# A change to a kernel

A Trainium2 kernel in raw Bass. Each change is traced through the code before it is run; then its result is given, and at the end why.

## The inputs

From the reference program:

~~~python
D_MODEL = 1024
BATCH = 1
SEQ = 512
DEPTH = 1
DEC_BATCH = 8
DEC_SEQ = 4
PAST_LEN = 4096
PAGE_SIZE = 128
MIX_WIDTH = D_MODEL
HGRN_WIDTH = MIX_WIDTH // 2
HGRN_HEADS = 4
HGRN_HEAD_DIM = HGRN_WIDTH // HGRN_HEADS
HGRN_KEY_DIM = 128
HGRN_KEY_WIDTH = HGRN_HEADS * HGRN_KEY_DIM
CONV_DIM = MIX_WIDTH - HGRN_WIDTH
CONV_GROUPS = 8
CONV_K = 3
IN_SIZES = [HGRN_KEY_WIDTH, HGRN_KEY_WIDTH, HGRN_WIDTH, HGRN_WIDTH,
            CONV_DIM, CONV_DIM, CONV_DIM]
N_IN = sum(IN_SIZES)
N_EXPERTS = 16
N_EXPERT_GROUPS = 4
EXPERTS_PER_GROUP = N_EXPERTS // N_EXPERT_GROUPS
TOP_K = 2
EXPERT_FF = 512
CHUNK = 64
ALPHA = (2 * DEPTH) ** 0.25
BETA = (8 * DEPTH) ** -0.25
LN_EPS = 1e-5
RMS_EPS = 1e-6
kernel_name = "hgrn2_shortconv_parallel_moe_decoder_step"
_drawn_inputs = setup_inputs
def setup_inputs(seed: int = 0) -> dict:
    key = jax.random.key(seed)
    ks = jax.random.split(key, 20)
    nrm = jax.random.normal
    f32 = jnp.float32
    return {
        "x_prompt": nrm(ks[0], (BATCH, SEQ, D_MODEL), f32),
        "x_sample": nrm(ks[1], (DEC_BATCH, DEC_SEQ, D_MODEL), f32),
        "state_hgrn": 0.5 * nrm(ks[2], (DEPTH, DEC_BATCH, HGRN_HEADS, HGRN_KEY_DIM, HGRN_HEAD_DIM), f32),
        "state_conv": nrm(ks[3], (DEPTH, DEC_BATCH, CONV_K - 1, CONV_DIM), f32),
        "w_in": nrm(ks[4], (DEPTH, D_MODEL, N_IN), f32) * D_MODEL ** -0.5,
        "w_out": nrm(ks[5], (DEPTH, MIX_WIDTH, D_MODEL), f32) * (MIX_WIDTH ** -0.5 * BETA),
        "lower_bounds": nrm(ks[6], (DEPTH, HGRN_KEY_WIDTH), f32),
        "hgrn_norm_g": 1.0 + 0.02 * nrm(ks[7], (DEPTH, HGRN_WIDTH), f32),
        "conv_w": nrm(ks[8], (DEPTH, CONV_K, CONV_DIM), f32) * CONV_K ** -0.5,
        "conv_norm_g": 1.0 + 0.02 * nrm(ks[9], (DEPTH, CONV_DIM), f32),
        "ln1_g": 1.0 + 0.02 * nrm(ks[10], (DEPTH, D_MODEL), f32),
        "ln1_b": 0.02 * nrm(ks[11], (DEPTH, D_MODEL), f32),
        "ln2_g": 1.0 + 0.02 * nrm(ks[12], (DEPTH, D_MODEL), f32),
        "ln2_b": 0.02 * nrm(ks[13], (DEPTH, D_MODEL), f32),
        "w_router": nrm(ks[14], (D_MODEL, N_EXPERTS), f32) * D_MODEL ** -0.5,
        "router_bias": 0.01 * nrm(ks[15], (N_EXPERTS,), f32),
        "w_gate": nrm(ks[16], (DEPTH, N_EXPERTS, D_MODEL, EXPERT_FF), f32) * D_MODEL ** -0.5,
        "w_up": nrm(ks[17], (DEPTH, N_EXPERTS, D_MODEL, EXPERT_FF), f32) * D_MODEL ** -0.5,
        "w_down": nrm(ks[18], (DEPTH, N_EXPERTS, EXPERT_FF, D_MODEL), f32) * (EXPERT_FF ** -0.5 * BETA),
    }
def setup_inputs(seed=0):
    import zlib
    import numpy as np
    out = dict(_drawn_inputs(seed))
    spreads = {}
    factors = {'ln2_g': 8.329, 'ln2_b': 7.927, 'router_bias': 3.388, 'hgrn_norm_g': 4.1}
    for name, (base, spread) in spreads.items():
        noise = np.random.default_rng([zlib.crc32(name.encode()), seed]).standard_normal(out[name].shape)
        drawn = base * np.exp(spread * noise) if base else spread * noise
        out[name] = __import__('jax').numpy.asarray(drawn.astype(out[name].dtype))
    for name, factor in factors.items():
        out[name] = (out[name] * factor).astype(out[name].dtype)
    return out
~~~

## The kernel

This version passes the check below. Parts that the changes do not touch are left out, as marked.

~~~python
from contextlib import ExitStack
import numpy as np
import concourse.bass as bass
from concourse import mybir
F32 = mybir.dt.float32
F32R = mybir.dt.float32r
U8 = mybir.dt.uint8
I32 = mybir.dt.int32
BF16 = mybir.dt.bfloat16
U32 = mybir.dt.uint32
ALU = mybir.AluOpType
ACT = mybir.ActivationFunctionType
AX = mybir.AxisListType.X
P = 128
D = 1024
KT = D // P
SEQ, DB, DS = 512, 8, 4
NS = DB * DS
T = SEQ + NS
HT = T // 2
NTT = (T + P - 1) // P
H = 4
NC = SEQ // P
# ... lines 24 to 30 left out
E, TOPG, FF = 16, 4, 512
# ... lines 32 to 40 left out
def out_tiles():
    out = []
    for o, (kind, _) in enumerate(ORDER):
        out += [(kind, o, j) for j in range(NTT if kind in TOKEN_MAJOR else CW // P)]
    return out
TILES = out_tiles()
# ... lines 47 to 49 left out
C_ID, C_TRI, C_ONE, C_SEL, C_RST, C_SM = 0, 128, 256, 384, 416, 416 + T
C_QM = C_SM + 90
C_IO = C_QM + DB * NS
C_N = C_IO + P
SM_E16, SM_G4, SM_VAL, SM_SEQ, SM_TOK, SM_BLK = 0, 16, 20, 25, 33, 38
def constants():
# ... lines 56 to 62 left out
    t = np.arange(T)
    c[:, C_RST:C_RST + T] = np.where(t < SEQ, t % P != 0, (t - SEQ) % DS != 0)
# ... lines 65 to 70 left out
    s[:, SM_VAL:SM_VAL + NTT] = (np.arange(NTT)[None, :] * P + p[:, None]) < T
    s[:, SM_SEQ:SM_SEQ + DB] = (p[:, None] // DS) == np.arange(DB)[None, :]
    c[:, C_QM:C_QM + DB * NS] = (np.arange(NS)[None, :] // DS == np.arange(DB)[:, None]).reshape(1, -1)
# ... lines 74 to 79 left out
def build(nc, a):
    ctx = ExitStack()
# ... lines 82 to 87 stand in the diff
        FA = ctx.enter_context(nc.sbuf_tensor("FA", [P, FW], F32))
        RA = ctx.enter_context(nc.sbuf_tensor("RA", [P, 68 * 256], F32R))
# ... lines 90 to 93 left out
        bank = [ctx.enter_context(nc.psum_tensor(f"bank{i}", [P, 512], F32)) for i in range(8)]
        def fa(off, n):
            return FA[:, off:off + n]
# ... lines 97 to 100 left out
        reset = const[:, C_RST:C_RST + T]
# ... lines 102 to 106 left out
        s0_decay = fa(o_small + 88 + H * NC, DB * H)
        rt = fa(o_small + 136, 464)
        assert o_small + 600 <= 2048
        K = 256
# ... lines 111 to 116 stand in the diff
        sg = fa(A0 + NTT * 512, NTT * 512).rearrange("p (t n) -> p t n", t=NTT)
        Q0 = 68 * K
        heads = lambda off: fa(off, H * T).rearrange("p (h t) -> p h t", h=H)
        q, k, b = heads(Q0), heads(Q0 + H * T), heads(Q0 + 2 * H * T)
        Z0 = Q0 + 3 * H * T
        z = heads(Z0)
        yc = heads(Z0)
        E0 = Z0 + H * T
        ex = [heads(E0), heads(E0 + H * T)]
        AT0 = E0 + 2 * H * T
        att = fa(AT0, H * NC * P).rearrange("p (h c t) -> p h c t", h=H, c=NC)
        att_s = fa(AT0 + H * NC * P, H * NS).rearrange("p (h t) -> p h t", h=H)
        U0 = AT0 + H * NC * P + H * NS
        u = fa(U0, 4 * UW).rearrange("p (j t) -> p j t", j=4)
        sq = heads(U0)
        SQ0 = U0 + 4 * UW
        cb = fa(SQ0, 4 * 18).rearrange("p (j t) -> p j t", j=4)
        cb_out = fa(SQ0 + 72, 512)
        assert SQ0 + 72 + 512 <= FW, (SQ0 + 584, FW)
# ... lines 136 to 142 stand in the diff
        o_n = [fa(B0 + 1024, 512), fa(B0 + 1536, 512)]
        q_msk = fa(U0, H * DB * NS).rearrange("p (h b t) -> p h b t", h=H, b=DB)
        r_conv = fa(B0 + 1024, T)[0:8, :]
        xr = fa(E0, NTT * D).rearrange("p (t n) -> p t n", t=NTT)
        ln = fa(Q0, 4 * D).rearrange("p (i n) -> p i n", i=4)
        x1T = [fa(U0, 2 * D).rearrange("p (k t) -> p k t", k=KT),
               fa(B0, 2 * D).rearrange("p (k t) -> p k t", k=KT),
               fa(Z0 + 1024, KT * NS).rearrange("p (k t) -> p k t", k=KT)]
        def half(off, n):
            return fa(off, n // 2).bitcast(BF16)
        row_hot = half(B0, 2 * NTT * P).rearrange("p (s r) -> p s r", s=2 * NTT)
        off_blk = fa(B0 + 1024, 2 * NTT * NBLK).rearrange("p (s b) -> p s b", s=2 * NTT)
        in_blk = half(B0 + 1536, 2 * 2 * NTT * NBLK).rearrange("p (s i b) -> p s i b", s=2 * NTT, i=2)
        H0 = Z0 + 1024 + KT * NS
        tri_h, ones_h, iota_h, choice = half(H0, P), half(H0 + 64, P), half(H0 + 128, P), half(H0 + 192, NTT * E + E)
        row = half(H0 + 256, 2 * NTT)
# ... lines 159 to 164 stand in the diff
            fa(28 * K, NTT * D).rearrange("p (t n) -> p t n", t=NTT)
        split = [[RA[:, (8 * (2 * s + w)) * K:(8 * (2 * s + w) + 8) * K] for w in range(2)] for s in range(3)]
        xT = [RA[:, 32 * K + w * KT * T:32 * K + (w + 1) * KT * T].rearrange("p (k t) -> p k t", k=KT)
              for w in range(2)]
        xgT = [[RA[:, (48 + 8 * par + 4 * w) * K:(52 + 8 * par + 4 * w) * K].rearrange("p (k t) -> p k t", k=KT)
                for w in range(2)] for par in range(2)]
        hT = [RA[:, (64 + 2 * w) * K:(66 + 2 * w) * K].rearrange("p (k t) -> p k t", k=4) for w in range(2)]
# ... lines 172 to 184 left out
        s_cb, s_cbt, s_cbo, s_cbs = sem("conv_tail"), sem("conv_tail_t"), sem("conv_tail_out"), sem("conv_state_stored")
# ... lines 186 to 191 stand in the diff
                                             sem("conv_reciprocal"), sem("conv_scale_spread"))
# ... lines 193 to 197 left out
        s_xr, s_lnp, s_lnp2, s_wr = sem("residual_in"), sem("ln1_params_in"), sem("ln2_params_in"), sem("router_in")
# ... lines 199 to 208 left out
        m_t, m_th, m_tl = sem("moe_x_transposed"), sem("moe_xT_hi"), sem("moe_xT_lo")
        m_hi, m_lo, m_use = sem("moe_hi"), sem("moe_lo"), sem("moe_chunk_used")
# ... lines 211 to 219 left out
        act_tiles = [n for n, (kind, _, _) in enumerate(TILES) if kind not in BY_DVE]
        dve_tiles = [n for n, (kind, _, _) in enumerate(TILES) if kind in BY_DVE]
# ... lines 222 to 231 left out
        def tiles_of(o):
            return [n for n, t in enumerate(TILES) if t[1] == o]
# ... lines 234 to 236 left out
        def conv_pieces(h, pb, ps):
            us = u[:, h, 2 + SEQ:UW].rearrange("p (b t) -> p b t", b=DB)
            return [(u[:, h, 2:2 + HT], pb[:, 0:HT]), (u[:, h, 2 + HT:2 + SEQ], ps[:, 0:SEQ - HT]),
                    (us[:, :, 2:2 + DS], ps[:, SEQ - HT:HT].rearrange("p (b t) -> p b t", b=DB))]
        def x_bank(m):
            return (0, 1, 2, 3, 4, 5, 6, 7, 3, 4)[m]
        def x_place(m):
# ... lines 244 to 249 stand in the diff
            return split[s][w].rearrange("p (k n) -> p k n", k=KT)
        def tok(tt):
            return slice(tt * P, min((tt + 1) * P, T))
        NP_LEVELS = (LEVELS + 1) * H
        OV_ORDER = (0, 1, 4, 5, 2, 3)
        mv1 = rt[:, 8:8 + 2 * NTT].rearrange("p (t s) -> p t s", s=2)
        eps_rms, eps_ln = rt[:, 20:21], rt[:, 21:22]
        shift = rt[:, 128:128 + NTT]
        stats = rt[:, 24:24 + 12 * NTT].rearrange("p (t s) -> p t s", t=NTT)
        NE = NTT * E
        ra = lambda i: rt[:, 88 + i * NE:88 + (i + 1) * NE]
# ... lines 261 to 265 left out
        gw = rt[:, 408:418]
# ... lines 267 to 276 left out
        ss, root = rt[:, 88:88 + 4 * NTT], rt[:, 108:108 + 4 * NTT]
        def raw_place(n, i=0):
            return n % NRAW, 16 * (n // NRAW + 1) + 16 * (6 * RING // NRAW) * i
        def gate_count(bi):
            return 2 if isinstance(bi, int) and bi == 0 else 6 * bi + 0
        def up_count(bi):
            return 4 if isinstance(bi, int) and bi == 0 else 6 * bi + 4
        def down_count(bi):
            if isinstance(bi, int) and bi == E - 1:
# ... lines 286 to 289 left out
        def count_of(bi, j):
            if isinstance(bi, int) and bi == 0:
                return {0: 1, 1: 2, 4: 3, 5: 4}[j]
            if isinstance(bi, int) and bi == E:
# ... lines 294 to 318 left out
        def _(sp):
# ... lines 320 to 345 left out
            for c in range(2, NCH + NWO):
# ... lines 347 to 349 left out
                if c == NCH:
                    sp.wait_ge(s_fill, 16)
                    sp.dma_start(s0, a["state_hgrn"][0].rearrange("b h k v -> k b h v")).then_inc(s_s0, 16)
# ... lines 353 to 356 left out
            sp.dma_start(h_gain, a["hgrn_norm_g"].broadcast_to([P, 512])).then_inc(s_hg, 16)
# ... lines 358 to 364 left out
            for i, name in enumerate(("ln1_g", "ln1_b")):
                sp.dma_start(ln[:, i, :], a[name].broadcast_to([P, D])).then_inc(s_lnp, 16)
# ... lines 367 to 376 stand in the diff
                return w[c * 512:(c + 1) * 512, :].rearrange("(p t) n -> p (t n)", t=4)
            def d_src(e, c):
                w = a["w_down"][0][e] if isinstance(e, int) else a["w_down"][0][bass.ds(e, 1)].squeeze(0)
# ... lines 380 to 385 left out
            def moe_loads(bi, s, chunks=range(6)):
# ... lines 387 to 393 stand in the diff
            sp.wait_ge(s_lo, NCH + NWO - 2)
# ... lines 395 to 400 left out
            for tt in range(NTT):
                sp.wait_ge(s_x1, tt + 1)
# ... lines 403 to 408 stand in the diff
            load(7, source(3, 1, 0))
            moe_loads(2, 2, range(1, 6))
            with sp.Fori(0, (E - 4) // RING) as i:
                for s in range(3, 3 + RING):
# ... lines 413 to 421 stand in the diff
                        with sp.If(v < n_over):
                            e = sp.value_load(itab[0:1, bass.ds(v + 1, 1)], min_val=0, max_val=E - 1)
# ... lines 424 to 429 stand in the diff
                else:
# ... lines 431 to 437 left out
            sp.wait_ge(s_sto, 16)
            sp.wait_ge(s_stp, 16)
        @block.gpsimd
        def _(pool):
            nc.gpsimd.memset(fa(32 * K, D), 0.0).then_inc(s_zero, 1)
            pool.wait_ge(s_zero, 1)
            pool.wait_ge(s_xl, 2 * NTT)
            fill_src = fa(32 * K, D).unsqueeze(1).broadcast_to([P, NOV, D])
            pool.wait_ge(s_lo, 2)
            pool.dma_start(yg_dram[E * P:NBLK * P, :].rearrange("(b p) n -> p b n", p=P), fill_src).then_inc(s_fill, 16)
            def exponents(l):
                L, n = 1 << l, T if l < SLEVELS else SEQ
# ... lines 450 to 453 left out
                mb = mid.broadcast_to(list(bl.shape))
# ... lines 455 to 460 left out
            for (c0, c1, w) in ((0, SEQ, P), (SEQ, T, DS)):
                bv = b[:, :, c0:c1].rearrange("p h (c t) -> p h c t", t=w)
                dv = ex[0][:, :, c0:c1].rearrange("p h (c t) -> p h c t", t=w)
                last = nc.gpsimd.tensor_tensor(dv, bv[:, :, :, w - 1:w].broadcast_to(list(bv.shape)), bv, ALU.subtract)
# ... lines 465 to 467 left out
            seq_cols = const[:, C_QM:C_QM + DB * NS].rearrange("p (b t) -> p b t", b=DB)
            for h in range(H):
                last = nc.gpsimd.tensor_tensor(q_msk[:, h], q[:, h, SEQ:T].unsqueeze(1).broadcast_to([P, DB, NS]), seq_cols, ALU.mult)
            last.then_inc(s_qm, 1)
            pool.wait_ge(s_hg, 16)
            for o in (NCH - 2, NCH - 1):
                half = slice((o % 2) * CW, (o % 2) * CW + CW)
                pool.wait_ge(s_eva, act_tiles.index(tiles_of(o)[-1]) + 1)
                nc.gpsimd.tensor_tensor(sg[:, 0:4, half], sg[:, 0:4, half],
                                        h_gain[:, half].unsqueeze(1).broadcast_to([P, 4, CW]), ALU.mult)
# ... lines 478 to 491 stand in the diff
                    out=xg[par], out_offset=None, in_=x1_dram,
                    in_offset=bass.IndirectOffsetOnAxis(ap=ids[:, bi:bi + 1].bitcast(U32), axis=0)).then_inc(m_xg[par], 16)
# ... lines 494 to 499 stand in the diff
            y_slot = yg_dram.rearrange("(b p) n -> b p n", p=P)
# ... lines 501 to 504 left out
            def step(bi, par):
                pool.wait_ge(m_t, bi)
# ... lines 507 to 513 left out
            for par in range(2):
                pool.wait_ge(m_st[par], 16 * (E // 2))
# ... lines 516 to 521 stand in the diff
                        gather(E + v, v % 2)
                        store(E + v, v % 2)
                        pool.wait_ge(m_st[v % 2], 16 * (E // 2) + 16 * (v // 2 + 1))
            for tt in range(NTT):
                rows = NS if tt == NTT - 1 else P
                for n, dst in enumerate((y_a, y_b)):
# ... lines 528 to 530 left out
            for tt in range(NTT - 1):
                pool.wait_ge(s_fs, tt + 1)
                nc.gpsimd.tensor_tensor(xr[:, tt, :], xr[:, tt, :], ln[:, 3, :], ALU.add).then_inc(s_yp, 1)
# ... lines 534 to 536 left out
        def _(act):
# ... lines 538 to 542 left out
            def x_hi_front(hf):
                for tt in range(NTT):
# ... lines 545 to 548 left out
                    nc.scalar.activation(xT[0][:, 4 * hf:4 * hf + 4, tok(tt)], src, ACT.Copy).then_inc(s_xh, 1)
            x_hi_front(0)
            act.wait_ge(s_w0, 16)
            nc.scalar.activation(split[0][0][:, 0:1024], raw[0][:, 0:1024], ACT.Copy).then_inc(s_h0, 1)
            x_hi_front(1)
            def hi(o):
# ... lines 555 to 560 left out
                nc.scalar.activation(split[o % 2][0][:, cs], raw[o % 3][:, cs], ACT.Copy).then_inc(s_hi, 1)
            def evacuate(o):
                for n in tiles_of(o):
                    kind, _, j = TILES[n]
                    if kind in BY_DVE:
# ... lines 566 to 590 left out
            for o in range(NCH + 1):
                if o >= 2:
                    evacuate(o - 2)
                if o == 2:
                    act.wait_ge(s_pt, 1)
                    nc.scalar.activation(params[:, 0:84], bank[7][:, 0:84], ACT.Copy).then_inc(s_pp, 1)
# ... lines 597 to 606 left out
                if o == 9:
                    act.wait_ge(s_selt, 1)
                    act.wait_ge(s_b, H)
                    nc.scalar.activation(const[0:8, C_RST:C_RST + 4 * P], bank[7][0:8, :], ACT.Copy).then_inc(s_sel, 1)
                if o == NCH - 1:
# ... lines 612 to 618 left out
                    nc.scalar.activation(cb_out[0:18, :], bank[7][0:18, :], ACT.Copy).then_inc(s_cbo, 1)
# ... lines 620 to 625 left out
            for j in range(4):
                act.wait_ge(s_cf, 2 * j + 2)
                nc.scalar.activation(xT[0][:, 4 + j, :], yc[:, j, :], ACT.Copy).then_inc(s_ch, 1)
# ... lines 629 to 636 left out
            def o_hi(i):
# ... lines 638 to 640 left out
                nc.scalar.activation(xT[0][:, 0:4, tok(tt)], o_bank(tt)[:, 0:4 * rows].rearrange("p (h t) -> p h t", h=H),
                                     ACT.Copy).then_inc(s_oh_, 1)
# ... lines 643 to 655 left out
            def normalise(tt):
                act.wait_ge(s_var, tt + 1)
                nc.scalar.activation(rt[:, tt:tt + 1], mv1[:, tt, 1:2], ACT.Sqrt, bias=eps_ln).then_inc(s_std, 1)
            def copy_x1T(tt):
                n = P if tt < 4 else NS
                for hf in range(2):
                    m = 2 * tt + hf
                    act.wait_ge(s_1t, m + 1)
                    nc.scalar.activation(x1T[tt // 2][:, 4 * hf:4 * hf + 4, (tt % 2) * P:(tt % 2) * P + n],
                                         x1t_bank(m)[:, 0:4 * n].rearrange("p (k t) -> p k t", k=4), ACT.Copy).then_inc(s_1c, 1)
# ... lines 666 to 672 left out
            nc.scalar.activation(rt[:, 440:441], eps_ln, ACT.Exp)
            for tt in range(3, NTT):
# ... lines 675 to 683 stand in the diff
                f = slot_free_count(bi, j)
                if f is not None:
                    act.wait_ge(m_use, f)
                nc.scalar.activation(split[split_slot(bi, j)][0], raw[place], ACT.Copy).then_inc(m_hi, 1)
            def x_hi(bi, par):
                for c in range(2):
                    act.wait_ge(m_t, bi + 1)
                    nc.scalar.activation(xgT[par][0][:, 4 * c:4 * c + 4, :], bank[c][:, :].rearrange("p (k t) -> p k t", k=4),
                                         ACT.Copy).then_inc(m_th, 1)
            def h_hi(bi):
                act.wait_ge(m_ht, bi + 1)
                nc.scalar.activation(hT[0][:, :, :], bank[4][:, :].rearrange("p (k t) -> p k t", k=4),
# ... lines 696 to 702 stand in the diff
                act.wait_ge(m_use, down_count(bi))
                if not (isinstance(bi, int) and bi < 2):
                    act.wait_ge(m_st[par], store_count(bi, par))
                nc.scalar.activation(ysb[par][:, 0:512], bank[5][:, :], ACT.Copy).then_inc(m_ya, 1)
            def step(bi, par, s=None, i=0):
                first, last = isinstance(bi, int) and bi == 0, isinstance(bi, int) and bi == E - 1
# ... lines 709 to 741 left out
            with act.If(0 < n_over):
                with act.Fori(0, NOV // RING) as i:
                    for r in range(RING):
                        v, par = RING * i + r, r % 2
                        with act.If(v < n_over):
                            x_hi(E + v, par)
                            for s in range(6):
# ... lines 749 to 753 left out
                                nc.scalar.activation(split[s % 3][0], raw[place], ACT.Copy).then_inc(m_hi, 1)
# ... lines 755 to 760 left out
                            nc.scalar.activation(ysb[par][:, 0:512], bank[5][:, :], ACT.Copy).then_inc(m_ya, 1)
            nc.scalar.activation(shift[:, 0:1], eps_ln, ACT.Sqrt)
            for tt in range(NTT):
# ... lines 764 to 767 left out
                if tt < NTT - 1:
                    act.wait_ge(s_fr, tt + 1)
                    nc.scalar.activation(xr[:, tt, :], xr[:, tt, :], ACT.Copy, scale=rt[:, tt:tt + 1]).then_inc(s_fs, 1)
        @block.vector
        def _(dve):
            tt_, ts_, stt = nc.vector.tensor_tensor, nc.vector.tensor_scalar, nc.vector.scalar_tensor_tensor
# ... lines 774 to 798 left out
            def evacuate(o):
                for n in tiles_of(o):
                    kind, _, j = TILES[n]
# ... lines 802 to 827 left out
                    else:
                        tt_(yc[:, h, 0:HT], yc[:, h, 0:HT], pb[:, 0:HT], ALU.mult)
                        tt_(yc[:, h, HT:T], yc[:, h, HT:T], ps[:, 0:HT], ALU.mult).then_inc(s_evd, 1)
# ... lines 831 to 838 left out
            def take_pairs(li):
                for h in range(H):
# ... lines 841 to 843 left out
                    if li == 0:
                        tt_(att[:, h, :, :], src, ident.unsqueeze(1).broadcast_to([P, NC, P]), ALU.mult).then_inc(s_pc, 1)
# ... lines 846 to 848 left out
                if li <= SLEVELS:
                    src = bank[7][0:NS, 0:H * NS].rearrange("p (h t) -> p h t", h=H)
                    if li == 0:
                        tt_(att_s[0:NS], src, ident[0:NS, 0:NS].unsqueeze(1).broadcast_to([NS, H, NS]), ALU.mult).then_inc(s_ps, 1)
# ... lines 853 to 857 left out
            for o_ in range(NCH + 1):
# ... lines 859 to 868 left out
                if o_ == 3:
                    dve.wait_ge(s_eva, 4)
                    stt(ex[0][:, :, :], z[:, :, :], -1.0, z[:, :, :], ALU.mult, ALU.max).then_inc(s_abs, 1)
                if o_ == 4:
                    dve.wait_ge(s_lnf, 1)
                    link(stt(z[:, :, :], z[:, :, :], 0.0, ex[0][:, :, :], ALU.min, ALU.subtract))
                    for h in range(H):
                        nc.vector.tensor_tensor_scan(b[:, h, :], reset, z[:, h, :], 0.0, ALU.mult, ALU.add).then_inc(s_b, 1)
# ... lines 877 to 881 left out
                if o_ == NCH - 1:
# ... lines 883 to 892 left out
                    nc.vector.tensor_copy(k_tok_s[0:NS], bank[4][0:NS, :].rearrange("p (h k) -> p h k", h=H)).then_inc(s_ktc, 1)
# ... lines 894 to 900 left out
            for c in range(NC):
# ... lines 902 to 905 left out
                else:
                    dve.wait_ge(s_st, c)
                    for h in range(H):
                        last = stt(state[:, c, h, :], state[:, c - 1, h, :], p_decay[:, h, c:c + 1], pb[:, h * P:(h + 1) * P],
                                   ALU.mult, ALU.add)
# ... lines 911 to 920 left out
            for i, tt in enumerate(range(NTT)):
# ... lines 922 to 925 left out
                nc.vector.tensor_reduce(ss[0:rows, 4 * i:4 * i + 4], o_sq[i % 2][0:rows, :].rearrange("p (h v) -> p h v", h=H),
                                        AX, ALU.add).then_inc(s_red, 1)
# ... lines 928 to 936 left out
                tt_(p3, p3, rr.unsqueeze(2).broadcast_to([rows, H, P]), ALU.mult).then_inc(s_on, 1)
# ... lines 938 to 940 left out
            def ln_gain(tt):
                dve.wait_ge(s_var, tt + 1)
                stt(xr[:, tt, :], xr[:, tt, :], mv1[:, tt, 0:1], ln[:, 0, :], ALU.subtract, ALU.mult).then_inc(s_xgn, 1)
            def ln_out(tt):
                dve.wait_ge(s_std, tt + 1)
                link(nc.vector.reciprocal(rt[:, tt:tt + 1], rt[:, tt:tt + 1]))
                dve.wait_ge(s_xgn, tt + 1)
                stt(xr[:, tt, :], xr[:, tt, :], rt[:, tt:tt + 1], ln[:, 1, :], ALU.mult, ALU.add).then_inc(s_x1, 1)
            def add_mix(half, tt):
# ... lines 950 to 954 left out
                stt(dst, dst, ALPHA, w_bank(half, tt)[0:rows, :], ALU.mult, ALU.add).then_inc(s_wc, 1)
# ... lines 956 to 969 stand in the diff
            nc.vector.tensor_copy(iota_h, const[:, C_IO:C_IO + P])
            nc.vector.memset(choice[:, 4 * E:NE + E], 0.0)
            for tt in range(NTT):
# ... lines 973 to 980 stand in the diff
                add_mix(1, tt)
# ... lines 982 to 985 left out
            bias_b = rt[:, 448:464].unsqueeze(1).broadcast_to([P, NTT, E])
# ... lines 987 to 992 left out
            prod = fa(B0 + 1024, 2 * NE)
            slot_f, tf, blk = rb(584, 2 * NTT), rb(600, 16), rb(616, 2 * NTT)
            bc = lambda v, n: v.unsqueeze(2).broadcast_to([P, v.shape[1], n])
# ... lines 996 to 1001 left out
            tt_(t3(r_l)[:, 0:4], bank[6][:, 0:4 * E].rearrange("p (t e) -> p t e", e=E), bias_b[:, 0:4], ALU.add)
            link(tt_(r_l[0:NS, 4 * E:NE], bank[6][0:NS, 4 * E:NE], rt[0:NS, 448:464], ALU.add))
# ... lines 1004 to 1007 left out
            tt_(pv[:, :, 0:2], p4[:, :, 0:2], p4[:, :, 2:4], ALU.add)
            tt_(pv[:, :, 2:4], p4[:, :, 0:4:2], p4[:, :, 1:4:2], ALU.add)
            tt_(pv[:, :, 4:5], p4[:, :, 0:1], p4[:, :, 3:4], ALU.add)
            link(tt_(pv[:, :, 5:6], p4[:, :, 1:2], p4[:, :, 2:3], ALU.add))
# ... lines 1012 to 1014 left out
            def first_max(out, vals, mxv, order, n):
                link(tt_(out, vals, bc(mxv, n), ALU.is_equal))
                link(tt_(out, out, order.unsqueeze(1).broadcast_to([P, NTT, n]), ALU.mult))
# ... lines 1018 to 1020 left out
            gmask = g1.unsqueeze(2).broadcast_to([P, NTT * TOPG, TOPG])
# ... lines 1022 to 1029 left out
            tt_(choice[0:NS, 4 * E:NE], r_o1[0:NS, 4 * E:NE], r_o2[0:NS, 4 * E:NE], ALU.add).then_inc(s_oh, 1)
# ... lines 1031 to 1057 left out
            for n in range(2):
# ... lines 1059 to 1061 left out
                tt_(row_hot[:, sl], iota_h.unsqueeze(1).broadcast_to([P, NTT, P]),
                    row[:, sl].unsqueeze(2).broadcast_to([P, NTT, P]), ALU.is_equal).then_inc(s_hot, 1)
# ... lines 1064 to 1074 left out
            def first_lo(n):
                dve.wait_ge(m_hi, n + 1)
                sl = split[split_slot(0, (0, 1, 4)[n])]
                tt_(sl[1], raw[n], f(sl[0]), ALU.subtract).then_inc(m_lo, 1)
            def mlo(bi, j, s=None, i=0):
# ... lines 1080 to 1082 left out
                tt_(sl[1], raw[place], f(sl[0]), ALU.subtract).then_inc(m_lo, 1)
# ... lines 1084 to 1092 left out
            def y_half(bi, par):
# ... lines 1094 to 1096 left out
                nc.vector.tensor_copy(ysb[par][:, 512:D], bank[6][:, :]).then_inc(m_yd, 1)
# ... lines 1098 to 1144 left out
            with dve.If(0 < n_over):
                with dve.Fori(0, NOV // RING) as i:
                    for r in range(RING):
                        v, par = RING * i + r, r % 2
                        with dve.If(v < n_over):
                            x_lo(E + v, par)
                            for s in range(6):
# ... lines 1152 to 1154 left out
                                tt_(split[s % 3][1], raw[raw_place(6 * E + 6 * r + s)[0]], f(split[s % 3][0]), ALU.subtract).then_inc(m_lo, 1)
# ... lines 1156 to 1158 left out
                                    dve.wait_ge(m_sg, E + v + 1)
                                    tt_(hbuf, silu_g, bank[3][:, :], ALU.mult).then_inc(m_h, 1)
# ... lines 1161 to 1172 stand in the diff
                sums = [bank[i][0:rows, :] for i in sum_banks(tt)]
                out = xr[0:rows, tt, :]
# ... lines 1175 to 1181 left out
                for g in range(2):
                    last = stt(out[:, 512 * g:512 * g + 512], sums[g], mv1[0:rows, tt, 0:1],
                               ln[0:rows, 2, 512 * g:512 * g + 512], ALU.subtract, ALU.mult)
# ... lines 1185 to 1187 left out
                nc.vector.reciprocal(rt[0:rows, tt:tt + 1], rt[0:rows, tt:tt + 1]).then_inc(s_fr, 1)
            dve.wait_ge(s_fr, NTT)
            stt(out, out, rt[0:rows, tt:tt + 1], ln[0:rows, 3, :], ALU.mult, ALU.add).then_inc(s_y1, 1)
        @block.tensor
        def _(pe):
            mm, tr = nc.tensor.matmul, nc.tensor.transpose
# ... lines 1194 to 1229 left out
            def project(o):
                pe.wait_ge(s_lo, o + 1)
                wh, wl = chunk_weights(o % 2, 0), chunk_weights(o % 2, 1)
                for n in tiles_of(o):
                    kind, _, j = TILES[n]
# ... lines 1235 to 1330 left out
            def prompt_o(c):
# ... lines 1332 to 1334 left out
                for h in range(H):
                    vh = slice(h * P, (h + 1) * P)
                    last = mm(bank[c][:, vh], att[:, h, c, :], v_tok[:, c, vh], start=True, stop=(c == 0))
                    if c:
                        last = mm(bank[c][:, vh], q[:, h, cols], state[:, c - 1, h, :], start=False, stop=True)
# ... lines 1340 to 1358 left out
            for h in range(H):
                vh = slice(h * P, (h + 1) * P)
                mm(bank[6][0:NS, vh], att_s[0:NS, h, :], v_tok[0:NS, 4, vh], start=True, stop=False)
                for bi in range(DB):
                    last = mm(bank[6][0:NS, vh], q_msk[:, h, bi, :], s0[:, bi, h, :], start=False, stop=(bi == DB - 1))
# ... lines 1364 to 1367 left out
            def mix(half, conv, tt):
# ... lines 1369 to 1372 left out
                for kt in range(4):
                    for i, (x_, w_) in enumerate(((0, wh), (0, wl), (1, wh))):
                        last = mm(w_bank(half, tt)[0:rows, :], xT[x_][:, k0 + kt, tok(tt)], w_[:, kt, :],
                                  start=(conv and kt == 0 and i == 0), stop=(not conv and kt == 3 and i == 2))
                last.then_inc(s_w, 1)
# ... lines 1378 to 1386 stand in the diff
            mix(0, True, 0)
# ... lines 1388 to 1394 left out
            mix(0, True, 4)
# ... lines 1396 to 1403 stand in the diff
                for kt in range(KT):
                    last = mm(bank[6][0:rows, tt * E:(tt + 1) * E], x1T[tt // 2][:, kt, c0:c0 + rows], wr[:, kt, :],
# ... lines 1406 to 1419 left out
            def last_mix(n):
                conv, tt = LAST_UNITS[n]
                if tt:
                    pe.wait_ge(s_wc, tt)
# ... lines 1424 to 1430 stand in the diff
            last_mix(6)
# ... lines 1432 to 1435 left out
            last_mix(9)
            for tt in range(2, NTT):
# ... lines 1438 to 1454 stand in the diff
                    rows, i = P if tt < 4 else NS, n * NTT + tt
                    for w in range(2):
                        last = mm(bank[5][:, 0:NBLK], row_hot[0:rows, i, :], in_blk[0:rows, i, w, :],
                                  start=(i == 0 and w == 0), stop=(i == 2 * NTT - 1 and w == 1))
            last.then_inc(s_tab, 1)
            def x_turn(bi, par):
                pe.wait_ge(m_xg[par], 8 * (bi - par) + 16)
                if not (isinstance(bi, int) and bi == 0):
# ... lines 1463 to 1466 left out
                last.then_inc(m_t, 1)
            def gate_up(out, par, slot, c, wait):
                pe.wait_ge(m_lo, wait)
                w = [split[slot][i].rearrange("p (t n) -> p t n", t=4) for i in range(2)]
                for t in range(4):
                    kt = 4 * c + t
                    for i, (x_, w_) in enumerate(((0, 0), (0, 1), (1, 0))):
                        last = mm(out[:, :], xgT[par][x_][:, kt, :], w[w_][:, t, :],
                                  start=(kt == 0 and i == 0), stop=(kt == KT - 1 and i == 2))
                last.then_inc(m_use, 1)
            def down(slot, c, wait):
                pe.wait_ge(m_lo, wait)
                w = [split[slot][i].rearrange("p (t n) -> p t n", t=2) for i in range(2)]
                for t in range(2):
                    kt = 2 * c + t
                    for i, (x_, w_) in enumerate(((0, 0), (0, 1), (1, 0))):
                        for g in range(2):
                            last = mm(bank[5 + g][:, :], hT[x_][:, kt, :], w[w_][:, t, 512 * g:512 * g + 512],
                                      start=(kt == 0 and i == 0), stop=(kt == 3 and i == 2))
                last.then_inc(m_use, 1)
            def h_turn(bi):
                pe.wait_ge(m_h, bi + 1)
                if not (isinstance(bi, int) and bi == 0):
# ... lines 1490 to 1494 left out
            def down_ready(bi):
                pe.wait_ge(m_hl, bi + 1)
                if not (isinstance(bi, int) and bi == 0):
                    pe.wait_ge(m_ya, bi)
                    pe.wait_ge(m_yd, bi)
            def step(bi, par):
                first, last = isinstance(bi, int) and bi == 0, isinstance(bi, int) and bi == E - 1
# ... lines 1502 to 1512 left out
                if not last:
# ... lines 1514 to 1520 stand in the diff
            step(2, 0)
# ... lines 1522 to 1550 left out
            def weigh(tt, d, src, first, last):
                rows = P if tt < 4 else NS
                for g, i in enumerate(sum_banks(tt)):
                    ins = mm(bank[i][0:rows, :], diag[0:rows, d, 0:rows], src[0:rows, tt, 512 * g:512 * g + 512],
# ... lines 1555 to 1589 left out
~~~

## The check

Each version is built for the chip and then run in the instruction-level simulator with its race detector on. The run must end, and the outputs must be finite and agree with the reference within bounds. A version can fail by a data race, a semaphore race, a deadlock, NaN or inf, wrong values, a read of memory that it has not written, or a refusal by the build. The simulator fills memory that was never written with NaN and refuses most reads of bytes that still belong to an earlier tile. The race detector takes semaphore waits and drains, with what follows from them, as order. Queue order serves between TensorE's matmuls and transposes, except in the row-tile case below; on another engine it does not order a compute instruction's write after an earlier compute instruction's read, whatever the distance. It also counts as data races, when nothing orders them, two engines on one PSUM bank and 32-partition quadrant, reads included; two matmuls from different row tiles of one tiling mode into one bank and quadrant; and two Pool instructions in which different Q7 cores both read or both write the same 16 partitions, the cores being counted from each operand's start partition. A wait on an engine's compute instruction covers its earlier compute instructions. Most reads of SBUF or PSUM bytes last written under another tensor's name are refused, padding included.

## Change 1, to the kernel above

~~~diff
--- before.py
+++ after.py
@@ -82,6 +82,7 @@
     def sem(name):
         return ctx.enter_context(nc.semaphore(name))
     with ctx:
+        su_dram = nc.dram_tensor("sample_updates", (H, P, DB * P), F32, kind="Internal").ap()
         x1_dram = nc.dram_tensor("x1_by_token", (T, D), F32, kind="Internal").ap()
         yg_dram = nc.dram_tensor("y_by_slot", (NBLK * P, D), F32, kind="Internal").ap()
         FW = 35472
@@ -111,6 +112,7 @@
         raw = [fa(8 * K + 2048 * i, 2048) for i in range(6)]
         raw += [fa(68 * K, 2048), fa(68 * K + 2 * H * T, 2048)]
         s0 = fa(32 * K, 4096).rearrange("p (b h v) -> p b h v", b=DB, h=H)
+        s0_end = fa(48 * K, 4096).rearrange("p (b h v) -> p b h v", b=DB, h=H)
         A0 = 48 * K
         xn = fa(A0, NTT * D).rearrange("p (t n) -> p t n", t=NTT)
         v_tok = fa(A0, NTT * 512).rearrange("p (t n) -> p t n", t=NTT)
@@ -136,7 +138,8 @@
         k_tok = fa(E0 + H * T, H * NC * P).rearrange("p (h c k) -> p h c k", h=H, c=NC)
         state = fa(E0, NC * H * P).rearrange("p (c h v) -> p c h v", c=NC, h=H)
         k_tok_s = fa(Q0 + H * T, 512).rearrange("p (h k) -> p h k", h=H)
-        v_msk = fa(Q0 + H * T + 512, DB * P).rearrange("p (b v) -> p b v", b=DB)
+        v_msk = [fa(off, DB * P).rearrange("p (b v) -> p b v", b=DB)
+                 for off in (Q0 + H * T + 512, AT0 + NTT * D - 2 * H * T)]
         h_gain = fa(Q0 + H * T + 1536, 512)
         B0 = Q0 + 2 * H * T
         o_sq = [fa(B0, 512), fa(B0 + 512, 512)]
@@ -159,6 +162,8 @@
         xg = [fa(56 * K, D), fa(60 * K, D)]
         wr = fa(Z0, KT * E).rearrange("p (k e) -> p k e", k=KT)
         silu_g, hbuf = fa(64 * K, 512), fa(66 * K, 512)
+        su_out = [fa(off, DB * P) for off in (U0, U0 + DB * P, 64 * K, 60 * K)]
+        su_end = [fa(off, DB * P).rearrange("p (b v) -> p b v", b=DB) for off in (Q0, Q0 + DB * P, B0, B0 + DB * P)]
         ysb = [fa(U0, D), fa(U0 + D, D)]
         diag = fa(Z0, (1 + 2 * NTT) * P).rearrange("p (i r) -> p i r", i=1 + 2 * NTT)
         y_a, y_b = fa(8 * K, NTT * D).rearrange("p (t n) -> p t n", t=NTT), \
@@ -186,6 +191,8 @@
         s_kt, s_ktc = sem("k_transposed"), sem("k_token_major")
         s_su, s_st, s_o, s_oc = sem("state_update"), sem("state_ready"), sem("o_made"), sem("o_copied")
         s_vm, s_sus, s_s0n, s_sto = sem("v_masked"), sem("sample_update"), sem("sample_state"), sem("sample_states_stored")
+        s_sue, s_sud, s_end, s_ovd = (sem("sample_update_copied"), sem("sample_update_stored"), sem("states_and_updates_in"),
+                                      sem("overflow_done"))
         s_stp = sem("prompt_state_stored")
         s_selt, s_sel = sem("groups_transposed"), sem("groups_t_ready")
         s_csq, s_cms, s_crt, s_crc, s_cbc = (sem("conv_squares"), sem("conv_mean_square"), sem("conv_root"),
@@ -244,6 +251,8 @@
             n = P if m % NTT < 4 else NS
             c0 = P if m == 2 * NTT - 1 else 0
             return bank[x_bank(m)][:, c0:c0 + 4 * n]
+        def update_bank(n):
+            return bank[(0, 1, 2, 3, 7, 0, 1, 2)[n]]
         def sum_banks(tt):
             return ((0, 1), (2, 3), (4, 7), (5, 6), (0, 1))[tt]
         def chunk_weights(s, w):
@@ -367,10 +376,6 @@
             sp.wait_ge(s_cl, 4)
             sp.dma_start(wr, a["w_router"].rearrange("(k p) e -> p k e", p=P)).then_inc(s_wr, 16)
             sp.dma_start(rt[:, 448:464], a["router_bias"].unsqueeze(0).broadcast_to([P, E])).then_inc(s_wr, 16)
-            sp.wait_ge(s_s0n, 2 * H)
-            sp.dma_start(a["out_hgrn_sample"][0].rearrange("b h k v -> k b h v"), s0).then_inc(s_sto, 16)
-            for i, name in ((2, "ln2_g"), (3, "ln2_b")):
-                sp.dma_start(ln[:, i, :], a[name].broadcast_to([P, D])).then_inc(s_lnp2, 16)
             w_gu = [a["w_gate"][0], a["w_up"][0]]
             def gu_src(which, e, c):
                 w = w_gu[which][e] if isinstance(e, int) else w_gu[which][bass.ds(e, 1)].squeeze(0)
@@ -387,7 +392,6 @@
                 for j in chunks:
                     sp.wait_ge(m_lo, count_of(bi, j) - NRAW)
                     load(count_of(s, j) - 1, source(j, bi, bi - 1))
-            sp.wait_ge(s_sto, 16)
             load(3, source(5, 0, None))
             load(4, source(0, 1, 0))
             load(5, source(1, 1, 0))
@@ -403,6 +407,11 @@
                 rows = P if tt < 4 else NS
                 sp.dma_start(x1_dram[tt * P:tt * P + rows, :], xr[0:rows, tt, :]).then_inc(s_x1s, 16)
             load(6, source(2, 1, 0))
+            for h in range(H):
+                sp.wait_ge(s_sue, 2 * h + 2)
+                sp.dma_start(su_dram[h], su_out[h]).then_inc(s_sud, 16)
+            for i, name in ((2, "ln2_g"), (3, "ln2_b")):
+                sp.dma_start(ln[:, i, :], a[name].broadcast_to([P, D])).then_inc(s_lnp2, 16)
             moe_loads(1, 1, (4, 5))
             moe_loads(2, 2, (0,))
             sp.wait_ge(m_t, 1)
@@ -413,9 +422,24 @@
                     moe_loads(RING * i + s, s)
             moe_loads(E - 1, E - 1)
             moe_loads(E, E, (2, 3))
+            def states_again():
+                sp.dma_start(s0_end, a["state_hgrn"][0].rearrange("b h k v -> k b h v")).then_inc(s_end, 16)
+            def updates_again(h):
+                sp.dma_start(su_end[h].rearrange("p b v -> p (b v)"), su_dram[h]).then_inc(s_end, 16)
+            sp.wait_ge(s_sud, 16 * H)
+            sp.wait_ge(m_lo, 6 * E - 2)
+            sp.wait_ge(m_t, E)
+            states_again()
+            sp.wait_ge(m_lo, 6 * E - 1)
+            updates_again(0)
+            updates_again(1)
+            sp.wait_ge(m_lo, 6 * E)
+            updates_again(2)
+            updates_again(3)
             sp.wait_ge(s_slot, 3)
             n_over = sp.value_load(itab[0:1, 0:1], min_val=0, max_val=NOV)
             with sp.If(0 < n_over):
+                sp.wait_ge(s_end, 16 * (H + 1))
                 with sp.Fori(0, NOV // RING) as i:
                     for r in range(RING):
                         v = RING * i + r
@@ -424,6 +448,12 @@
                             for o, j in enumerate(OV_ORDER):
                                 sp.wait_ge(m_lo, 6 * E + 6 * v + o + 1 - NRAW)
                                 load(6 * E + 6 * r + o, source(j, e, e))
+                sp.wait_ge(s_ovd, 1)
+                states_again()
+                for h in range(H):
+                    updates_again(h)
+            sp.wait_ge(s_s0n, H)
+            sp.dma_start(a["out_hgrn_sample"][0].rearrange("b h k v -> k b h v"), s0_end).then_inc(s_sto, 16)
             for tt in range(NTT):
                 if tt < NTT - 1:
                     sp.wait_ge(s_yp, tt + 1)
@@ -478,14 +508,15 @@
                 nc.gpsimd.tensor_tensor(sg[0:NS, 4, half], sg[0:NS, 4, half], h_gain[0:NS, half], ALU.mult).then_inc(s_sg, 1)
             seq_mask = small[0:NS, SM_SEQ:SM_SEQ + DB].unsqueeze(2).broadcast_to([NS, DB, P])
             def mask_values(h):
-                nc.gpsimd.tensor_tensor(v_msk[0:NS], v_tok[0:NS, 4, h * P:(h + 1) * P].unsqueeze(1).broadcast_to([NS, DB, P]),
+                nc.gpsimd.tensor_tensor(v_msk[h % 2][0:NS], v_tok[0:NS, 4, h * P:(h + 1) * P].unsqueeze(1).broadcast_to([NS, DB, P]),
                                         seq_mask, ALU.mult).then_inc(s_vm, 1)
             mask_values(0)
             pool.wait_ge(s_stp, 16)
             pool.wait_ge(s_o, NTT)
             nc.gpsimd.memset(xr[:, 4, :], 0.0).then_inc(s_xr0, 1)
-            for h in range(1, H):
-                pool.wait_ge(s_sus, 2 * h)
+            mask_values(1)
+            for h in range(2, H):
+                pool.wait_ge(s_sus, 2 * (h - 1))
                 mask_values(h)
             def gather(bi, par):
                 pool.indirect_dma_start(
@@ -494,6 +525,7 @@
             pool.wait_ge(s_x1s, 16 * NTT)
             pool.wait_ge(s_ids, 1)
             gather(0, 0)
+            pool.wait_ge(s_sud, 16 * H)
             gather(1, 1)
             pool.wait_ge(m_t, 1)
             gather(2, 0)
@@ -516,6 +548,7 @@
             pool.wait_ge(s_slot, 3)
             n_over = pool.value_load(itab[0:1, 0:1], min_val=0, max_val=NOV)
             with pool.If(0 < n_over):
+                pool.wait_ge(s_end, 16 * (H + 1))
                 for v in range(NOV):
                     with pool.If(v < n_over):
                         pool.wait_ge(m_t, E + v)
@@ -675,9 +708,20 @@
                 copy_x1T(tt)
             act.wait_ge(s_rl, 1)
             nc.scalar.activation(r_p, r_l, ACT.Exp).then_inc(s_re, 1)
-            for n, j in enumerate((0, 1, 4)):
+            def copy_update(n):
+                act.wait_ge(s_sus, n + 1)
+                nc.scalar.activation(su_out[n // 2][:, 512 * (n % 2):512 * (n % 2) + 512], update_bank(n)[:, :],
+                                     ACT.Copy).then_inc(s_sue, 1)
+            def first_hi(n, j):
                 act.wait_ge(m_raw[n], 16)
                 nc.scalar.activation(split[split_slot(0, j)][0], raw[n], ACT.Copy).then_inc(m_hi, 1)
+            for n in range(4):
+                copy_update(n)
+            first_hi(0, 0)
+            first_hi(1, 1)
+            for n in range(4, 2 * H):
+                copy_update(n)
+            first_hi(2, 4)
             def mhi(bi, j, s=None, i=0):
                 place, loaded = raw_place(count_of(bi if s is None else s, j) - 1, i)
                 act.wait_ge(m_raw[place], loaded)
@@ -696,7 +740,9 @@
                                      ACT.Copy).then_inc(m_hh, 1)
             def silu(bi):
                 act.wait_ge(m_use, gate_count(bi))
-                if not (isinstance(bi, int) and bi == 0):
+                if isinstance(bi, int) and bi == 0:
+                    act.wait_ge(s_sud, 16 * H)
+                else:
                     act.wait_ge(m_h, bi)
                 nc.scalar.activation(silu_g, bank[2][:, :], ACT.Silu).then_inc(m_sg, 1)
             def y_half(bi, par):
@@ -956,14 +1002,6 @@
                 dve.wait_ge(s_wc, n)
                 nc.vector.bn_stats(stats[:, tt, 6 * half:6 * half + 6], xr[:, tt, cols]).then_inc(s_dv, 1)
                 chain[0] += 1
-            def new_states(h):
-                for g in range(2):
-                    dve.wait_ge(s_sus, 2 * h + g + 1)
-                    for i in range(4):
-                        bi = 4 * g + i
-                        last = stt(s0[:, bi, h, :], s0[:, bi, h, :], s0_decay[:, bi * H + h:bi * H + h + 1],
-                                   bank[1 + g][:, i * P:(i + 1) * P], ALU.mult, ALU.add)
-                    last.then_inc(s_s0n, 1)
             dve.wait_ge(s_o, NTT)
             nc.vector.tensor_copy(tri_h, tri)
             nc.vector.tensor_copy(ones_h, ones)
@@ -973,8 +1011,6 @@
                 add_mix(0, tt)
                 if tt == 1:
                     lo(NCH + 2)
-                if tt < H:
-                    new_states(tt)
             lo(NCH + 3)
             dve.wait_ge(s_lnp, 32)
             for tt in range(NTT):
@@ -1161,12 +1197,20 @@
                             dve.wait_ge(m_use, 6 * E + 6 * v + 6)
                             dve.wait_ge(m_st[par], 16 * (E // 2 + r // 2) + 8 * RING * i)
                             nc.vector.tensor_copy(ysb[par][:, 512:D], bank[6][:, :]).then_inc(m_yd, 1)
+                nc.vector.memset(rt[:, 441:442], 0.0).then_inc(s_ovd, 1)
+                dve.wait_ge(s_end, 32 * (H + 1))
             ts_(diag[:, 0, :], ident, ALPHA, None, ALU.mult).then_inc(s_diag, 1)
             for tt in range(NTT):
                 rows = P if tt < 4 else NS
                 for n in range(2):
                     ts_(diag[0:rows, 1 + 2 * tt + n, 0:rows], ident[0:rows, 0:rows],
                         gw[0:rows, n * NTT + tt:n * NTT + tt + 1], None, ALU.mult).then_inc(s_diag, 1)
+            dve.wait_ge(s_end, 16 * (H + 1))
+            for h in range(H):
+                for bi in range(DB):
+                    last = stt(s0_end[:, bi, h, :], s0_end[:, bi, h, :], s0_decay[:, bi * H + h:bi * H + h + 1],
+                               su_end[h][:, bi, :], ALU.mult, ALU.add)
+                last.then_inc(s_s0n, 1)
             dve.wait_ge(s_lnp2, 32)
             for tt in range(NTT):
                 rows = P if tt < 4 else NS
@@ -1378,9 +1422,10 @@
             def sample_updates(h):
                 pe.wait_ge(s_vm, h + 1)
                 for g in range(2):
-                    if h:
-                        pe.wait_ge(s_s0n, 2 * h + g - 1)
-                    mm(bank[1 + g][:, :], k_tok_s[0:NS, h, :], v_msk[0:NS, 4 * g:4 * g + 4, :],
+                    n = 2 * h + g
+                    if n >= 5:
+                        pe.wait_ge(s_sue, n - 4)
+                    mm(update_bank(n)[:, :], k_tok_s[0:NS, h, :], v_msk[h % 2][0:NS, 4 * g:4 * g + 4, :],
                        start=True, stop=True).then_inc(s_sus, 1)
             pe.wait_ge(s_cl, 4)
             pe.wait_ge(s_st, NC)
@@ -1396,8 +1441,6 @@
             for tt in range(NTT):
                 pe.wait_ge(s_ol, tt + 1)
                 mix(0, False, tt)
-                if tt < H:
-                    sample_updates(tt)
             def logits(tt):
                 rows, c0 = P if tt < 4 else NS, (tt % 2) * P
                 pe.wait_ge(s_1c, 2 * tt + 2)
@@ -1424,7 +1467,6 @@
                 mix(1, conv, tt)
             for n in range(6):
                 last_mix(n)
-            pe.wait_ge(s_s0n, 2 * H)
             pe.wait_ge(s_wc, NTT)
             pe.wait_ge(s_wr, 32)
             turn_x1(0)
@@ -1438,17 +1480,19 @@
                 turn_x1(tt)
                 logits(tt - 1)
             logits(NTT - 1).then_inc(s_lg, 1)
-            def keep_clock(n):
+            def keep_clock(n, to):
                 idle = RA[:, 32 * K + KT * T:32 * K + KT * T + 640]
                 for _ in range(n):
-                    mm(bank[0][:, :], idle[:, 512:640], idle[:, 0:512], start=True, stop=True)
-            keep_clock(16)
+                    mm(to[:, :], idle[:, 512:640], idle[:, 0:512], start=True, stop=True)
+            sample_updates(0)
+            sample_updates(1)
+            keep_clock(4, bank[5])
             pe.wait_ge(s_oh, 1)
             mm(bank[4][:, 0:NE + E], tri_h, choice, start=True, stop=False)
             for j in range(1, NTT + 1):
                 last = mm(bank[4][:, j * E:NE + E], ones_h, choice[:, 0:NE + E - j * E], start=False, stop=(j == NTT))
             last.then_inc(s_rk, 1)
-            keep_clock(12)
+            sample_updates(2)
             for n in range(2):
                 pe.wait_ge(s_hot, n + 1)
                 for tt in range(NTT):
@@ -1514,7 +1558,10 @@
                     x_turn(bi + 1, 1 - par)
                 gate_up(bank[3], par, split_slot(bi, 4), 0, count_of(bi, 4))
                 gate_up(bank[3], par, split_slot(bi, 5), 1, count_of(bi, 5))
-            keep_clock(28)
+            sample_updates(3)
+            pe.wait_ge(s_sue, 4)
+            keep_clock(16, bank[3])
+            pe.wait_ge(s_sue, 2 * H)
             x_turn(0, 0)
             step(0, 0)
             step(1, 1)
~~~

### Trace

1. The hunks in order.
- New DRAM tensor `su_dram`, shape (4, 128, 1024).
- `s0_end` at FA column 48K = 12288, 4096 wide.
- `v_msk` becomes two buffers.
- `su_out` (4 buffers) and `su_end` (4 buffers), 1024 columns each.
- New semaphores `s_sue`, `s_sud`, `s_end`, `s_ovd`.
- `update_bank(n)` gives banks 0,1,2,3,7,0,1,2.
- SP loses `wait_ge(s_s0n, 2*H)`, the `s0` store, the ln2 loads and `wait_ge(s_sto, 16)`.
- SP stores `su_out` and loads ln2 after `load(6, ...)`.
- SP reloads states and updates late, again after overflow, then stores `s0_end`.
- Pool: alternating `v_msk`, a wait on `s_sud` before `gather(1, 1)`, a wait on `s_end` in the overflow branch.
- ACT: eight `copy_update` copies, and `silu(0)` waits on `s_sud`.
- DVE: `new_states` removed, a late update loop added.
- PE: `sample_updates` moves to the routing phase, `wait_ge(s_s0n, 2*H)` goes, and `keep_clock` changes bank.

2. Addresses, in FA columns. T = 544, H*T = 2176, Q0 = 17408, B0 = 21760, Z0 = 23936, E0 = 26112, AT0 = 30464, U0 = 32640.
- `xr` is 26112..31232 and `ln` is 17408..21504, so `ln[:,2]` is 19456..20480 and `ln[:,3]` is 20480..21504.
- `k_tok_s` is 19584..20096, `v_msk[0]` is 20096..21120, and `v_msk[1]` starts at 30464+5120-4352 = 31232 and ends at 32256. It lies clear of `xr` and below U0.
- `su_out` is 32640..33664, 33664..34688, 16384..17408 (over `silu_g` and `hbuf`) and 15360..16384 (`xg[1]`).
- `su_end` is 17408..18432, 18432..19456, 21760..22784 and 22784..23808.
- `raw[3]` is 8192..10240, `raw[4]` is 10240..12288, `raw[5]` is 12288..14336, `raw[6]` is 17408..19456 and `raw[7]` is 21760..23808.

3. The removed waits on SP, against `s0`. `s0` is 8192..12288, which is `raw[3]` and `raw[4]`. Its remaining reader is the PE matmul with `s0[:, bi, h, :]`. `load(3)` and `load(4)` follow `sp.wait_ge(s_cl, 4)` and `sp.wait_ge(s_lo, NCH + NWO - 2)`. DVE issues `lo(NCH + 2)` after `dve.wait_ge(s_o, NTT)`, so a wait that reaches that increment carries the sample matmul with it. Whether it reaches it depends on NWO, whose value is left out.

4. The removed waits on SP, against `v_tok`. `v_tok` is 12288..14848, five tiles of 512 columns. `raw[5]` covers 12288..14336, tiles 0 to 3, which are read only by `prompt_o` and earlier work. Tile 4 is 14336..14848, outside `raw[5]`, so `load(5)` cannot touch what `mask_values` reads.

5. Does anything else overwrite `v_tok` tile 4 before the late `mask_values`? `xg[0] = fa(56*K, D)` is 14336..15360 and covers it exactly.
- Its writer is `gather(0, 0)` on the Pool queue, issued right after `mask_values(3)`.
- `mask_values(3)` reads `v_tok[0:NS, 4, 384:512]`, columns 14720..14848.
- Between them Pool waits only on `s_x1s` ≥ 80 and `s_ids` ≥ 1.
- By the check, off TensorE, queue order does not order a write after an earlier compute instruction's read, so one of those waits has to follow from `s_vm` ≥ 4.

6. How the old code closed this. PE's `sample_updates(3)` waited on `s_vm` ≥ 4 inside the `mix(0, False, tt)` loop. That came before `turn_x1`, the logits and the table, so `s_ids` followed from the completion of `mask_values(3)`.

7. The new code. The only wait for `s_vm` ≥ 4 is in `sample_updates(3)`, which now stands after `last.then_inc(s_tab, 1)`.
- `s_x1s` comes from SP's stores behind `s_x1`, which come from DVE's `ln_out`, long before any update matmul.
- `s_ids` is incremented in lines that are left out. The last printed PE result on the routing path is `s_tab`. At that point PE has waited only for `s_vm` ≥ 3, through `sample_updates(2)`.
- `mask_values(3)` is released by `s_sus` ≥ 4, after `sample_updates(1)`, and its completion is seen by nobody until `sample_updates(3)`.
- The new `pool.wait_ge(s_sud, 16*H)` does follow from it, through `s_sue` = 8, `s_sus` = 8 and `s_vm` = 4. It stands after `gather(0, 0)` and so guards only `gather(1, 1)` and what follows it.

The gather's write to 14336..15360 is unordered against the read of 14720..14848 on partitions 0..31. This is a data race on every schedule.

8. Could `s_ids` depend on a later ACT copy and so close step 7? Only `copy_update(6)` and `copy_update(7)` follow `sample_updates(3)`. They increment `s_sue` to 7 and 8, whose printed waiters are SP (`s_sue` ≥ 8) and PE before `x_turn(0, 0)`. No DVE wait on `s_sue` is added, so the diff gives the routing path no such edge.

9. Deadlock in the update chain.
- `s_vm` reaches 1 and 2 without waits on `s_sus`.
- h=2 needs `s_sus` ≥ 2 and h=3 needs `s_sus` ≥ 4, both given by `sample_updates(0)` and `sample_updates(1)`.
- n=5 waits `s_sue` ≥ 1, n=6 waits ≥ 2 and n=7 waits ≥ 3. ACT reaches copies 0..3 after `s_rl`, which needs only the logits.
- `first_hi(0,0)` and `first_hi(1,1)` need raw loads issued before SP's `s_sue` waits.
- `gather(0, 0)` precedes the `s_sud` wait, and `s_sud` = 64 needs nothing from the gathers.

No cycle appears.

10. PSUM reuse.
- n=5, 6, 7 reuse banks 0, 1, 2 from n=0, 1, 2, and each waits `s_sue` ≥ n-4, which covers the copy of n-5.
- `keep_clock(16, bank[3])` follows `s_sue` ≥ 4.
- `x_turn(0, 0)` follows `s_sue` ≥ 8.
- The first writes into banks 1, 2 and 3 may meet earlier `copy_x1T` reads. `logits(4)` waits `s_1c` ≥ 10, which covers all ten copies.

11. The ln2 loads overwrite `k_tok_s` and `v_msk[0]`. They are issued after `s_sue` ≥ 8, which follows all eight matmuls. `su_out[0]` and `su_out[1]` overwrite `x1T[0]`, and each copy waits on `s_sus`, whose matmul follows the logits on PE. `su_out[2]` is guarded by the `s_sud` wait in `silu(0)`.

12. The late reloads.
- `s0_end` covers `raw[5]`, `xg[0]` and `xg[1]`, behind `m_lo` ≥ 94 and `m_t` ≥ 16.
- `su_end` covers `raw[6]` and `raw[7]`, behind `m_lo` ≥ 95 and ≥ 96. With eight raw buffers, loads 93, 94 and 95 land in places 5, 6 and 7, which matches.
- `s_end` is waited only at the full counts 80 and 160.
- The second batch follows `s_ovd`, and in that branch SP has already waited for 80.
- `s_s0n` now counts to 4, matching `wait_ge(s_s0n, H)`.

13. Weighing. Step 7 gives an unordered write of `xg[0]` over the bytes that `mask_values(3)` reads. It comes from moving the `s_vm` ≥ 4 wait behind `s_tab`, and it does not depend on timing. The `s0` overwrite in step 3 is a possible earlier fault of the same kind. No deadlock or illegal operand was found. The forecast is a data race, first reported at `gather(0, 0)`.

Verdict before the run: it fails with a data race (chance of passing: 10 in 100).

### Result

The version failed with a data race.

~~~text
RaceCondition: Single-core race (core 0)
WRITE(FA) without proper synchronization with prior op READ(FA) which is Pool instruction #36, but this WRITE is only synchronized with Pool instructions through #35. The current op is SDMA packets on SWDGE queue 0 (qPoolDynamic) engines 0,1,2,3,4,5,6,7,8,9,10,11,12,13,14,15 (#1 on engine 0).
Prior Instruction I-675 :  PL TensorTensor wait:S[sample_update]>=4 out=[dt.float32@FA_set+31232:[[35472, 32], [1, 1024]]] in=[dt.float32@FA_set+14720:[[35472, 32], [0, 8], [1, 128]], dt.float32@FA_set+985:[[35472, 32], [1, 8], [0, 128]]] op=AluOpType.mult  update:S[v_masked]++1
Current Instruction I-680 :  PL DMACopy out=[dt.float32@FA_set+14336:[[35472, 128], [1, 1024]]] in=[dt.float32@x1_by_token_set:[[1024, 544], [1, 1024]], dt.uint32@ids_set:[[24, 128], [1, 1]], R[Pool_last_index_678]] queue=qPoolDynamic mode=Copy oob_is_err=True cce_op=AluOpType.bypass single_packet=False ant_dge_precooked=False  update:S[moe_x_in0]+=16
~~~

## Trying a fix

Steps 5 to 7 found it: the current op is `gather(0, 0)`, writing FA from 14336; Pool #36 is `mask_values(3)`, reading from 14720, and ordering reaches only #35. Pool must wait for `s_vm` at `H` before that gather, leaving the moved updates in place.

~~~diff
--- before.py
+++ after.py
@@ -525,4 +525,5 @@
             pool.wait_ge(s_x1s, 16 * NTT)
             pool.wait_ge(s_ids, 1)
+            pool.wait_ge(s_vm, H)
             gather(0, 0)
             pool.wait_ge(s_sud, 16 * H)
~~~

`s_vm` reaches 4 only when `mask_values(3)` completes, so the gather's write then follows its read. That instruction precedes the wait on Pool and needs only `s_sus` at 4, so no cycle is added. No count or address changes. The remaining risk is a fault after the first gather: PSUM reuse in the late updates, or the reloads into `s0_end` and `su_end`. The printed waits cover these, so a pass is likely. Chance of passing: 86 in 100.

The patched version passed the check.

The run confirms that the wait for `s_vm` at `H` clears the race and adds no deadlock; the patched version was not run on a chip. It cures the fault and keeps the moved updates. It gives up the freedom of `gather(0, 0)` to start before the fourth mask completes. "The printed waits cover these" goes too far: the reloads rest also on `NRAW` and load counts in left-out lines, which the try guessed at.

## Why change 1 failed

The rule comes from the check: off TensorE, queue order does not put a write after an earlier compute instruction's read. In the original kernel the order came through PE: `sample_updates(3)` waited for `s_vm` ≥ 4 inside the `mix(0, False, tt)` loop, ahead of the logits and `s_tab`.

Whether a chip is exposed is open (not run). The Trainium skill, "GPSIMD Engine Reference", says a Pool instruction's completion holds back only what waits on its semaphore, not the next Pool instruction. But it also says a core starts the next instruction only after its own share of the last. The mask reads partitions 0 to 31, the share of cores 0 and 1. The skill's page "DMA: Bandwidth & Descriptors" shows cores 0 and 1 as the ones that build the descriptors of a DMA issued from GpSimd. If that holds for this gather, their reads come first; no run on a chip has tested it.

The trace in hindsight. Step 7 decided it, building on the overlap found in step 5. Step 5's "covers it exactly" is loose: `xg[0]` covers tile 4, which is 14336..14848, and also the 512 columns after it. The overlap with the mask's read stands.

Step 3 misplaces a wait. In the printed order `load(3)` and `load(4)` stand before `sp.wait_ge(s_lo, NCH + NWO - 2)`, so that wait does not guard them and `NWO` does not decide the matter. What orders them after the readers of `s0` is likely a wait in left-out SP lines.

Other steps rested on left-out lines. Step 7 depended on where `s_ids` is incremented, and the message agrees with its reading. Step 12 assumed eight raw buffers for `NRAW` and left-out load counts.

The patched version differs from the failing one only by the `s_vm` wait. It keeps both loads over `s0` unchanged and passed, so the checker found no race at step 3. It also found no deadlock or bank conflict in steps 9 to 12.

To carry over. When a consumer's semaphore wait moves later in its engine's stream, list every buffer reuse that was ordered through that wait. Check in particular a DMA issued from the Pool queue into bytes that the preceding Pool instruction reads.
